# A change to a kernel

A Trainium2 kernel in Tile. Each change is traced through the code before it is run; then its result is given, and at the end why.

## The inputs

From the reference program:

~~~python
D_MODEL = 1024
BATCH = 1
SEQ = 512
DEPTH = 1
MLA_HEADS = 4
QK_NOPE_DIM = 64
QK_ROPE_DIM = 32
V_HEAD_DIM = 64
Q_RANK = D_MODEL // 4
KV_RANK = D_MODEL // 8
ROPE_BASE = 10000.0
Q_BLOCK = 128
SG_GROUPS = 4
SG_WIDTH = D_MODEL // 4
SG_CHUNK = 128
CONV_WIDTH = D_MODEL // 4
CONV_K = 3
POOL_WINDOWS = (2, 4, 8, 16)
POOL_WIDTH = D_MODEL // 4
POOL_GROUP = POOL_WIDTH // 4
N_BRANCH = 4
D_FF = 4 * D_MODEL
EPS = 1e-6
N_IN = Q_RANK + KV_RANK + QK_ROPE_DIM + 2 * SG_WIDTH + 3 * CONV_WIDTH + POOL_WIDTH + N_BRANCH * D_MODEL
kernel_name = 'hybrid_gated_mla_sgmlp_conv_pool_block'
_first_inputs = setup_inputs
_narrow_inputs = setup_inputs
~~~

The reference program's inputs, by name, type and shape:

~~~text
x: float32 [1, 512, 1024]
positions: int32 [1, 512]
norm_mix_pre: float32 [1, 1024]
w_in: float32 [1, 1024, 6048]
gate_b: float32 [1, 4096]
q_norm: float32 [1, 256]
w_uq: float32 [1, 256, 384]
kv_norm: float32 [1, 128]
w_ukv: float32 [1, 128, 512]
w_br_mla: float32 [1, 256, 1024]
sg_ln_g: float32 [1, 256]
sg_ln_b: float32 [1, 256]
sg_w: float32 [1, 4, 128, 128]
sg_b: float32 [1, 4, 128]
w_br_sg: float32 [1, 256, 1024]
conv_w: float32 [1, 3, 256]
w_br_conv: float32 [1, 256, 1024]
pool_w: float32 [1, 4, 64, 64]
pool_scale: float32 [1, 256]
w_br_pool: float32 [1, 256, 1024]
w_out: float32 [1, 1024, 1024]
norm_mix_post: float32 [1, 1024]
norm_ffn_pre: float32 [1, 1024]
w_ff1: float32 [1, 1024, 4096]
w_ff2: float32 [1, 4096, 1024]
norm_ffn_post: float32 [1, 1024]
~~~

## The kernel

This version passes the check below.

~~~python
import math
from contextlib import ExitStack
import numpy as np
import concourse.bass as bass
import concourse.tile as tile
from concourse import mybir
from concourse.masks import make_identity
F32 = mybir.dt.float32
F32R = mybir.dt.float32r
I32 = mybir.dt.int32
AF = mybir.ActivationFunctionType
ALU = mybir.AluOpType
AX = mybir.AxisListType
PSUM = bass.MemoryType.PSUM
P = 128
S = 512
NT = S // P
D = 1024
KD = D // P
H = 4
DN, DR, DV = 64, 32, 64
DQ = DN + DR
QR, KVR = 256, 128
NA = QR + KVR + DR
SGW = 256
DFF = 4096
NFF = DFF // P
EPS = 1e-6
WINDOWS = (2, 4, 8, 16)
WARM = 8
TWO_PI = 2.0 * math.pi
def _pieces(v, bits):
    out = []
    for b in bits:
        if b is None or v == 0.0:
            out.append(float(np.float32(v)))
            v = 0.0
            continue
        m, e = math.frexp(v)
        c = math.ldexp(round(math.ldexp(m, b)), e - b)
        out.append(c)
        v -= c
    return out
def _centred(v):
    return v - TWO_PI * round(v / TWO_PI)
_C0 = dict(gpre=KD, invf=16)
_C1 = dict(gateb=32, qn=2, kvn=1, convw=6, pscale=2, invw=2, invc=32, sgb=256, lng=256, lnb=256, sgw=512)
def _cols(spec):
    at, o = {}, 0
    for k, n in spec.items():
        at[k] = (o, o + n)
        o += n
    return at, o
C0, NC0 = _cols(_C0)
C1, NC1 = _cols(_C1)
LINE = 64
def lines(n):
    return -(-n // LINE) * LINE
def build(ctx, tc, d, out):
    nc = tc.nc
    DVE, POOL = nc.vector, nc.gpsimd
    class InOrder:
        def __init__(self, engine, on):
            self.engine, self.on = engine, on
        def __getattr__(self, name):
            op = getattr(self.engine, name)
            def issue(*a, **k):
                ins = op(*a, **k)
                if self.on:
                    tc.keep_in_program_order(ins)
                return ins
            return issue
    PE, ACT = InOrder(nc.tensor, True), InOrder(nc.scalar, False)
    def f(t):
        return t.bitcast(F32)
    const = ctx.enter_context(tc.tile_pool(name="const", bufs=1))
    wp = ctx.enter_context(tc.tile_pool(name="wp", bufs=1))
    def load(src, n=1024):
        raw = wp.tile([P, 1024], F32, tag="raw", name="raw", bufs=3)
        nc.sync.dma_start(raw[:, :n], src)
        return raw
    def split_w(raw, n=1024):
        hi = wp.tile([P, 1024], F32R, tag="wh", name="wh", bufs=5)
        lo = wp.tile([P, 1024], F32R, tag="wl", name="wl", bufs=5)
        ACT.copy(hi[:, :n], raw[:, :n])
        DVE.tensor_tensor(lo[:, :n], raw[:, :n], f(hi)[:, :n], ALU.subtract)
        return hi, lo
    def weights(src, n=1024):
        return split_w(load(src, n), n)
    def mm3(ps, lhs, rhs, start, stop, more=False):
        k = dict(skip_group_check=more)
        PE.matmul(ps, lhs[0], rhs[0], start=start, stop=False, **k)
        PE.matmul(ps, lhs[0], rhs[1], start=False, stop=False, **k)
        PE.matmul(ps, lhs[1], rhs[0], start=False, stop=stop, **k)
    def sl(pair, *ix):
        return pair[0][ix], pair[1][ix]
    def rsqrt(dst, src, n):
        POOL.tensor_tensor(dst, src, nhalf[:, :n], ALU.pow)
    c0 = const.tile([P, NC0], F32, name="c0")
    pos = const.tile([P, NT], I32, name="pos")
    POOL.dma_start(pos, d["pos"])
    ident = const.tile([P, P], F32, name="ident")
    make_identity(nc, ident)
    ones = const.tile([P, P], F32, name="ones")
    POOL.memset(ones, 1.0)
    nhalf = const.tile([P, 8], F32, name="nhalf")
    POOL.memset(nhalf, -0.5)
    warm = const.tile([P, P], F32, name="warm")
    DVE.memset(warm, 0.0)
    const.tile([P, 16], F32, name="fill")
    act0 = const.tile([P, 1], F32, name="act0")
    ACT.copy(act0, warm[:, :1])
    mask = const.tile([P, P], F32, name="mask")
    POOL.memset(mask, 0.0)
    POOL.affine_select(out=mask, in_=mask, compare_op=ALU.is_ge, fill=-3.0e38, base=0,
                       pattern=[[-1, P]], channel_multiplier=1)
    def k0(n):
        return c0[:, C0[n][0]:C0[n][1]]
    def k1(n):
        return c1[:, C1[n][0]:C1[n][1]]
    s1 = ctx.enter_context(ExitStack())
    zp = s1.enter_context(tc.tile_pool(name="zp", bufs=1))
    outs = s1.enter_context(tc.tile_pool(name="outs", bufs=1))
    gp = s1.enter_context(tc.tile_pool(name="gp", bufs=1))
    mm = ctx.enter_context(tc.tile_pool(name="mm", bufs=8, space=PSUM))
    def bank(name):
        return mm.tile([P, 512], F32, tag="mm", name=name)
    ps = bank("warm")
    for _ in range(WARM):
        PE.matmul(ps[:, :P], warm, warm, start=True, stop=True)
    zh = zp.tile([P, KD, S], F32R, name="zh")
    zl = zp.tile([P, KD, S], F32R, name="zl")
    z = (zh, zl)
    rbc = zp.tile([P, S], F32, name="rbc")
    rx = zp.tile([P, lines(NT)], F32, name="rx")[:, :NT]
    cs = zp.tile([P, 2, NT, 16], F32, name="cs")
    c1 = zp.tile([P, lines(NC1)], F32, name="c1")[:, :NC1]
    def halves(name):
        return [outs.tile([P, 2, S], F32R, name=f"{name}{c}") for c in "hl"]
    aT, bT, cT, dT = halves("a"), halves("b"), halves("c"), halves("d")
    s2 = ExitStack()
    st = s2.enter_context(tc.tile_pool(name="st", bufs=1, reuse_waits="tile"))
    groups = ((0, 1), (1, 2), (2, 4), (4, 6), (6, 8))
    xts, was = [], []
    for a, b in groups:
        xt = st.tile([P, 2, S], F32, tag="xT", name="xT", bufs=4)
        if a == 0:
            nc.sync.dma_start(xt[:, 0, :S // 2], d["xT"][:, 0, :S // 2])
            nc.sync.dma_start(c0, d["c0"])
        else:
            nc.sync.dma_start(xt[:, :b - a, :], d["xT"][:, a:b, :])
        xts.append(xt)
        wa = st.tile([P, 2, NA], F32, tag="wA", name="wA", bufs=3)
        nc.sync.dma_start(wa[:, :b - a, :], d["wA"][:, a:b, :])
        was.append(wa)
        if a == 0:
            nc.sync.dma_start(xt[:, 0, S // 2:], d["xT"][:, 0, S // 2:])
    wv = [load(d["wV"][i]) for i in range(2)]
    wah = st.tile([P, KD, NA], F32R, name="wah")
    wal = st.tile([P, KD, NA], F32R, name="wal")
    cos, sin = cs[:, 0], cs[:, 1]
    def rope_tables():
        n2, n1 = 2.0 ** 22, 2.0 ** 11
        c_a, c_b, c_c = _pieces(TWO_PI, (12, 12, None))
        ph = _pieces(_centred(n2), (11, 11, None))
        th = _pieces(_centred(n1), (11, 11, None))
        def small(name, dt=F32):
            return st.tile([P, NT, 16], dt, name=name)
        posf = st.tile([P, NT], F32, name="posf")
        DVE.tensor_copy(posf, pos)
        ang, ii = small("ang"), small("ii", I32)
        kn, km, kk_, sres, lres = small("kn"), small("km"), small("kk"), small("sres"), small("lres")
        DVE.tensor_tensor(ang, posf.unsqueeze(2).broadcast_to([P, NT, 16]),
                          k0("invf").unsqueeze(1).broadcast_to([P, NT, 16]), ALU.mult)
        def rint(dst, src, scale):
            DVE.tensor_scalar(ii, src, scale, None, ALU.mult)
            DVE.tensor_copy(dst, ii)
        def fma(dst, a, c, b):
            DVE.scalar_tensor_tensor(dst, a, c, b, ALU.mult, ALU.add)
        rint(kn, ang, 1.0 / n2)
        fma(ang, kn, -n2, ang)
        rint(km, ang, 1.0 / n1)
        fma(lres, km, -n1, ang)
        DVE.tensor_scalar(sres, km, th[0], None, ALU.mult)
        fma(sres, kn, ph[0], sres)
        rint(kk_, sres, 1.0 / TWO_PI)
        fma(sres, kk_, -c_a, sres)
        fma(sres, kk_, -c_b, sres)
        fma(sres, km, th[1], sres)
        fma(sres, kn, ph[1], sres)
        fma(sres, kk_, -c_c, sres)
        fma(sres, km, th[2], sres)
        fma(sres, kn, ph[2], sres)
        rint(kk_, lres, 1.0 / TWO_PI)
        fma(lres, kk_, -c_a, lres)
        fma(lres, kk_, -c_b, lres)
        fma(lres, kk_, -c_c, lres)
        DVE.tensor_tensor(sres, sres, lres, ALU.add)
        rint(kk_, sres, 1.0 / TWO_PI)
        fma(sres, kk_, -c_a, sres)
        fma(sres, kk_, -c_b, sres)
        fma(sres, kk_, -c_c, sres)
        top = 3.1415925
        DVE.tensor_scalar(sres, sres, top, -top, ALU.min, ALU.max)
        DVE.scalar_tensor_tensor(lres, sres, -1.0, sres, ALU.mult, ALU.max)
        DVE.tensor_scalar(lres, lres, -1.0, 0.5 * math.pi, ALU.mult, ALU.add)
        return lres, sres
    psA = [bank("psA") for _ in range(NT)]
    for (a, b), xt, wa in zip(groups, xts, was):
        if a == 1:
            angles = rope_tables()
        for k in range(a, b):
            g = k0("gpre")[:, k:k + 1]
            if k == 0:
                DVE.tensor_copy(wah[:, k, :], wa[:, k - a, :])
            for c in (slice(0, S // 2), slice(S // 2, S)) if k == 0 else (slice(0, S),):
                ACT.activation(zh[:, k, c], xt[:, k - a, c], AF.Copy, scale=g)
                ins = DVE.scalar_tensor_tensor(zl[:, k, c], xt[:, k - a, c], g, f(zh)[:, k, c], ALU.mult, ALU.subtract)
                if k == 0:
                    tc.keep_in_program_order(ins)
            if k:
                ACT.copy(wah[:, k, :], wa[:, k - a, :])
            DVE.tensor_tensor(wal[:, k, :], wa[:, k - a, :], f(wah)[:, k, :], ALU.subtract)
            for i, (zz, ww) in enumerate(((zh, wah), (zl, wah), (zh, wal))):
                for t in range(NT):
                    PE.matmul(psA[t][:, :NA], zz[:, k, t * P:(t + 1) * P], ww[:, k, :],
                              start=k == 0 and i == 0, stop=k == KD - 1 and i == 2)
    wv = [split_w(w) for w in wv]
    ssx = st.tile([P, NT], F32, name="ssx")
    for t in range(NT):
        xk = st.tile([P, D], F32, tag="xk", name="xk", bufs=3)
        nc.sync.dma_start(xk, d["x"][t * P:(t + 1) * P, :])
        ACT.activation(xk, xk, AF.Square, accum_out=ssx[:, t:t + 1])
    ACT.on = True
    ACT.activation(cos, angles[0], AF.Sin)
    ACT.activation(sin, angles[1], AF.Sin)
    DVE.tensor_scalar(ssx, ssx, 1.0 / D, EPS, ALU.mult, ALU.add)
    rsqrt(rx, ssx, NT)
    dg = gp.tile([P, S], F32, tag="g", name="dg", bufs=6)
    for t in range(NT):
        DVE.tensor_scalar(dg[:, t * P:(t + 1) * P], ident, rx[:, t:t + 1], None, ALU.mult)
    nc.sync.dma_start(c1, d["c1"])
    s2.close()
    s3 = ExitStack()
    sp = s3.enter_context(tc.tile_pool(name="sp", bufs=1, reuse_waits="tile"))
    bp = s3.enter_context(tc.tile_pool(name="bp", bufs=1, reuse_waits="tile"))
    def split(dst, j, src):
        ACT.copy(dst[0][:, j, :], src)
        DVE.tensor_tensor(dst[1][:, j, :], src, f(dst[0])[:, j, :], ALU.subtract)
    ahead = {}
    def feature_block(name, i):
        w = ahead.pop((name, i), None) or weights(d[name][i])
        ps = bank("fb")
        for k in range(KD):
            mm3(ps, sl(w, slice(None), slice(k * P, (k + 1) * P)), sl(z, slice(None), k, slice(None)), k == 0, k == KD - 1)
        return ps
    def branches():
        gv = bp.tile([P, NT, SGW], F32, name="gv")
        mv = bp.tile([P, NT, 2], F32, name="mv")
        rv = bp.tile([P, NT], F32, name="rv")
        wsg = bp.tile([P, 4, P], F32, name="wsg")
        wpo = bp.tile([P, 2, P], F32, name="wpo")
        for t in range(NT):
            ps = bank("sgv")
            for k in range(KD):
                mm3(ps[:, :SGW], sl(z, slice(None), k, slice(t * P, (t + 1) * P)),
                    sl(wv[k // 4], slice(None), slice((k % 4) * SGW, (k % 4 + 1) * SGW)), k == 0, k == KD - 1)
            ACT.activation(gv[:, t, :], ps[:, :SGW], AF.Gelu_apprx_tanh, scale=rx[:, t:t + 1])
            bs = bp.tile([P, 6], F32, tag="bs", name="bs", bufs=2)
            DVE.bn_stats(bs, gv[:, t, :])
            DVE.bn_aggr(mv[:, t, :], bs)
            yield
        POOL.affine_select(out=wsg, in_=k1("sgw").rearrange("p (g t) -> p g t", g=4), compare_op=ALU.is_ge,
                           fill=0.0, base=0, pattern=[[0, 4], [1, P]], channel_multiplier=-1)
        POOL.memset(wpo, 0.0)
        for g in range(4):
            o = (g % 2) * 64
            nc.sync.dma_start(wpo[o:o + 64, g // 2, o:o + 64], d["wpool"][g])
        def scaled(dst, i):
            DVE.tensor_tensor(dst, feature_block("wF", i), rbc, ALU.mult)
        def tmp(name, n=S):
            return bp.tile([P, 528], F32, tag=name, name=name)[:, :n]
        us_ = []
        for j in range(2):
            u = bp.tile([P, S], F32, tag="po", name="gu", bufs=2)
            scaled(u, j)
            ACT.activation(u, u, AF.Gelu_apprx_tanh)
            us_.append(u)
            yield
            if j:
                continue
            DVE.tensor_scalar(rv, mv[:, :, 1], EPS, None, ALU.add)
            rsqrt(rv, rv, NT)
            for t in range(NT):
                DVE.tensor_scalar(gv[:, t, :], gv[:, t, :], mv[:, t, 0:1], rv[:, t:t + 1], ALU.subtract, ALU.mult)
                DVE.tensor_tensor(gv[:, t, :], gv[:, t, :], k1("lng"), ALU.mult)
                DVE.tensor_tensor(gv[:, t, :], gv[:, t, :], k1("lnb"), ALU.add)
        def spatial():
            for j in range(2):
                ps = bank("sg")
                for n in range(NT):
                    for gg in range(2):
                        g = 2 * j + gg
                        PE.matmul(ps[gg * 64:(gg + 1) * 64, n * P:(n + 1) * P], gv[:, n, g * 64:(g + 1) * 64], wsg[:, g, :],
                                  start=True, stop=True)
                s = tmp("s")
                DVE.tensor_tensor(s.rearrange("p (n t) -> p n t", n=NT), ps.rearrange("p (n t) -> p n t", n=NT),
                                  k1("sgb")[:, j * P:(j + 1) * P].unsqueeze(1).broadcast_to([P, NT, P]), ALU.add)
                DVE.tensor_tensor(s, us_[j], s, ALU.mult)
                split(bT, j, s)
        def mix(j, po):
            ps = bank("pm")
            PE.matmul(ps, wpo[:, j, :], po, start=True, stop=True)
            sc = k1("pscale")[:, j:j + 1]
            ACT.activation(dT[0][:, j, :], ps, AF.Copy, scale=sc)
            DVE.scalar_tensor_tensor(dT[1][:, j, :], ps, sc, f(dT[0])[:, j, :], ALU.mult, ALU.subtract)
        pooled = []
        for j in range(2):
            pp = tmp("zc", S + 16)
            POOL.memset(pp[:, :16], 0.0)
            scaled(pp[:, 16:], 8 + j)
            if j == 0:
                spatial()
            src, sums, w = pp, [], 1
            while w < WINDOWS[2 * j + 1]:
                dst = tmp(("u", "s")[len(sums) % 2], S + 16)
                a = 2 * w - 1
                DVE.tensor_tensor(dst[:, a:], src[:, a:], src[:, a - w:S + 16 - w], ALU.add)
                sums.append(dst)
                src, w = dst, 2 * w
            po = bp.tile([P, S], F32, tag="po", name="po", bufs=2)
            for gg in range(2):
                r = slice(gg * 64, (gg + 1) * 64)
                sw = sums[-2 + gg]
                DVE.scalar_tensor_tensor(po[r], sw[r, 16:], k1("invw")[r, j:j + 1], pp[r, 16:], ALU.mult, ALU.subtract)
                DVE.tensor_tensor(po[r, :16], sw[r, 16:32], k1("invc")[r, j * 16:(j + 1) * 16], ALU.mult)
                DVE.tensor_tensor(po[r, :16], po[r, :16], pp[r, 16:32], ALU.subtract)
            pooled.append(po)
            yield
        cw = k1("convw")
        for j in range(2):
            zc = tmp("zc", S + 2)
            xin, y = tmp("u"), tmp("s")
            POOL.memset(zc[:, :2], 0.0)
            scaled(xin, 2 + 3 * j)
            yield
            scaled(zc[:, 2:], 3 + 3 * j)
            mix(j, pooled[j])
            DVE.tensor_tensor(zc[:, 2:], zc[:, 2:], xin, ALU.mult)
            DVE.tensor_scalar(y, zc[:, 0:S], cw[:, j * 3:j * 3 + 1], None, ALU.mult)
            for k in (1, 2):
                DVE.scalar_tensor_tensor(y, zc[:, k:k + S], cw[:, j * 3 + k:j * 3 + k + 1], y, ALU.mult, ALU.add)
            yield
            bg = tmp("u")
            scaled(bg, 4 + 3 * j)
            DVE.tensor_tensor(y, y, bg, ALU.mult)
            split(cT, j, y)
            yield
    def gate(b, i):
        ps = feature_block("wG", 4 * b + i)
        g = gp.tile([P, S], F32, tag="g", name="g", bufs=6)
        DVE.tensor_tensor(g, ps, rbc, ALU.mult)
        return g
    gates = []
    def merge(b):
        for i, g in enumerate(gates):
            ACT.activation(g, g, AF.Sigmoid, bias=k1("gateb")[:, i * 8 + b:i * 8 + b + 1])
        w = weights(d["wB"][b])
        prev = None
        for i, br in ((1, bT), (2, cT), (3, dT), (0, aT)):
            g = gates[i]
            ps = bank("y")
            for k in range(2):
                mm3(ps, sl(w, slice(None), slice((2 * i + k) * P, (2 * i + k + 1) * P)),
                    sl(br, slice(None), k, slice(None)), k == 0, k == 1)
            DVE.tensor_tensor(g, g, ps, ALU.mult)
            if prev is not None:
                DVE.tensor_tensor(g, g, prev, ALU.add)
            prev = g
        ACT.copy(mh[:, b, :], prev)
        DVE.tensor_tensor(ml[:, b, :], prev, f(mh)[:, b, :], ALU.subtract)
        gates.clear()
    others = branches()
    done = object()
    def other():
        if next(others, done) is done and len(gates) < 4:
            gates.append(gate(0, len(gates)))
    s3a = ExitStack()
    ap_ = s3a.enter_context(tc.tile_pool(name="ap", bufs=1, reuse_waits="tile"))
    cA = ap_.tile([P, NT, NA], F32, name="cA")
    ssc = ap_.tile([P, 2, NT], F32, name="ssc")
    rc = ap_.tile([P, 2, NT], F32, name="rc")
    sq = ap_.tile([P, QR], F32, name="sq")
    for t in range(NT):
        ACT.activation(sq, psA[t][:, :QR], AF.Square, accum_out=ssc[:, 0, t:t + 1])
        ACT.activation(sq[:, :KVR], psA[t][:, QR:QR + KVR], AF.Square, accum_out=ssc[:, 1, t:t + 1])
    ahead["wF", 0] = weights(d["wF"][0])
    wq = weights(d["uq"], 2 * H * DQ)
    wk = weights(d["ukv"], H * (DN + DV))
    DVE.tensor_tensor(rc[:, 0], rx, rx, ALU.mult)
    for j, n in enumerate((QR, KVR)):
        DVE.tensor_tensor(ssc[:, j], ssc[:, j], rc[:, 0], ALU.mult)
        DVE.tensor_scalar(ssc[:, j], ssc[:, j], 1.0 / n, EPS, ALU.mult, ALU.add)
    rsqrt(rc.rearrange("p a t -> p (a t)"), ssc.rearrange("p a t -> p (a t)"), 2 * NT)
    for j in range(2):
        DVE.tensor_tensor(rc[:, j], rc[:, j], rx, ALU.mult)
    for t in range(NT):
        ACT.activation(cA[:, t, :QR], psA[t][:, :QR], AF.Copy, scale=rc[:, 0, t:t + 1])
        DVE.tensor_scalar(cA[:, t, QR:QR + KVR], psA[t][:, QR:QR + KVR], rc[:, 1, t:t + 1], None, ALU.mult)
        DVE.tensor_scalar(cA[:, t, QR + KVR:], psA[t][:, QR + KVR:NA], rx[:, t:t + 1], None, ALU.mult)
    def rope(x1, x2, cos, sin, tmp):
        a, b, c, e = tmp
        DVE.tensor_tensor(a, x1, cos, ALU.mult)
        DVE.tensor_tensor(b, x2, sin, ALU.mult)
        DVE.tensor_tensor(c, x2, cos, ALU.mult)
        DVE.tensor_tensor(e, x1, sin, ALU.mult)
        DVE.tensor_tensor(x1, a, b, ALU.subtract)
        DVE.tensor_tensor(x2, c, e, ALU.add)
    def rtmp():
        return [ap_.tile([P, 4, 16], F32, tag=f"rt{j}", name=f"rt{j}", bufs=2) for j in range(4)]
    rope(cA[:, :, NA - 32:NA - 16], cA[:, :, NA - 16:], cos, sin, rtmp())
    other()
    other()
    psr = bank("psr")
    for t in range(NT):
        PE.matmul(psr[:, t * P:(t + 1) * P], ones, dg[:, t * P:(t + 1) * P], start=True, stop=True)
    DVE.tensor_copy(rbc, psr)
    other()
    other()
    def transposed(dst, src, scale):
        ps = bank("tr")
        for t in range(NT):
            PE.transpose(ps[:, t * P:(t + 1) * P], src(t), ident)
        ACT.activation(dst[0], ps, AF.Copy, scale=scale)
        DVE.scalar_tensor_tensor(dst[1], ps, scale, f(dst[0]), ALU.mult, ALU.subtract)
    cq, ck = cT, sl(dT, slice(None), 0, slice(None))
    for j in range(2):
        transposed(sl(cq, slice(None), j, slice(None)), lambda t: cA[:, t, j * P:(j + 1) * P], k1("qn")[:, j:j + 1])
    transposed(ck, lambda t: cA[:, t, QR:QR + P], k1("kvn"))
    qT = [[sp.tile([DQ, S], F32R, name=f"q{c}{h}") for c in "hl"] for h in range(H)]
    kT = [[sp.tile([DQ, S], F32R, name=f"k{c}{h}") for c in "hl"] for h in range(H)]
    def split_rows(dst, rows, src):
        ACT.copy(dst[0][rows, :], src)
        DVE.tensor_tensor(dst[1][rows, :], src, f(dst[0])[rows, :], ALU.subtract)
    v = sp.tile([P, NT, H * DV], F32, name="v")
    ACT.on = False
    other()
    ps = bank("kr")
    for t in range(NT):
        PE.transpose(ps[:DQ, t * P:(t + 1) * P], cA[:, t, NA - DQ:], ident)
    for h in range(H):
        split_rows(kT[h], slice(DN, DQ), ps[DN:DQ, :])
    q = ap_.tile([P, NT, H * DQ], F32, name="q")
    qr = q[:, :, H * DN:].rearrange("p t (h e) -> p t h e", h=H)
    for t in range(NT):
        ps = bank("q")
        for k in range(2):
            mm3(ps[:, :H * DQ], sl(cq, slice(None), k, slice(t * P, (t + 1) * P)),
                sl(wq, slice(None), slice(k * H * DQ, (k + 1) * H * DQ)), k == 0, k == 1)
        ACT.copy(q[:, t], ps[:, :H * DQ])
        rope(qr[:, t, :, :16], qr[:, t, :, 16:],
             cos[:, t].unsqueeze(1).broadcast_to([P, H, 16]), sin[:, t].unsqueeze(1).broadcast_to([P, H, 16]), rtmp())
    for j in range(2):
        ps = bank("kn")
        mm3(ps, sl(wk, slice(None), slice(j * P, (j + 1) * P)), ck, True, True)
        split_rows(kT[2 * j], slice(0, DN), ps[:DN, :])
        split_rows(kT[2 * j + 1], slice(0, DN), ps[DN:, :])
    for t in range(NT):
        ps = bank("v")
        mm3(ps[:, :H * DV], sl(ck, slice(None), slice(t * P, (t + 1) * P)), sl(wk, slice(None), slice(H * DN, 512)), True, True)
        ACT.copy(v[:, t, :], ps[:, :H * DV])
    other()
    for j in range(3):
        ps = bank("qT")
        for t in range(NT):
            PE.transpose(ps[:, t * P:(t + 1) * P], q[:, t, j * P:(j + 1) * P], ident)
        if j < 2:
            split_rows(qT[2 * j], slice(0, DN), ps[:DN, :])
            split_rows(qT[2 * j + 1], slice(0, DN), ps[DN:, :])
        else:
            for h in range(H):
                split_rows(qT[h], slice(DN, DQ), ps[h * DR:(h + 1) * DR, :])
    other()
    s3a.close()
    scale = DQ ** -0.5
    s3c = ExitStack()
    tp = s3c.enter_context(tc.tile_pool(name="tp", bufs=1, reuse_waits="tile"))
    po, sums, held = {}, {}, {}
    def scores(t, h):
        n = (t + 1) * P
        if h == 0:
            sums[t] = tp.tile([P, H], F32, tag="sums", name="sums", bufs=2)
        ps = bank("s")
        wide = max(n, 2 * P)
        mm3(ps[:, :wide], sl(qT[h], slice(None), slice(t * P, n)), sl(kT[h], slice(None), slice(0, wide)), True, True)
        DVE.tensor_tensor(ps[:, t * P:n], ps[:, t * P:n], mask, ALU.add)
        m = tp.tile([P, 2], F32, tag="m", name="m", bufs=3)
        DVE.reduce_max(m[:, 0:1], ps[:, :n], axis=AX.X)
        DVE.tensor_scalar(m[:, 1:2], m[:, 0:1], -scale, None, ALU.mult)
        p = tp.tile([P, S], F32, tag="p", name="p", bufs=3)
        ACT.activation(p[:, :n], ps[:, :n], AF.Exp, bias=m[:, 1:2], scale=scale, accum_out=sums[t][:, h:h + 1])
        held[t, h] = p
    def turn(t, h):
        p, n = held.pop((t, h)), (t + 1) * P
        ps = bank("pT")
        for j in range(t + 1):
            PE.transpose(ps[:, j * P:(j + 1) * P], p[:, j * P:(j + 1) * P], ident)
        pT = tp.tile([P, S], F32, tag="pT", name="pT", bufs=3)
        ACT.copy(pT[:, :n], ps[:, :n])
        held[t, h] = pT
    def values(t, h):
        pT = held.pop((t, h))
        if h == 0:
            po[t] = bank("po")
        for j in range(t + 1):
            PE.matmul(po[t][:, h * DV:(h + 1) * DV], pT[:, j * P:(j + 1) * P], v[:, j, h * DV:(h + 1) * DV],
                      start=j == 0, stop=j == t)
        if h == H - 1:
            r = tp.tile([P, H], F32, tag="rs", name="rs", bufs=2)
            DVE.reciprocal(r, sums[t])
            o = tp.tile([P, H, DV], F32, tag="o", name="o", bufs=2)
            DVE.tensor_tensor(o, po[t][:, :H * DV].rearrange("p (h e) -> p h e", h=H),
                              r.unsqueeze(2).broadcast_to([P, H, DV]), ALU.mult)
            held[t] = o
    def heads(t):
        o = held.pop(t).rearrange("p h e -> p (h e)")
        ps = bank("oT")
        for j in range(2):
            PE.transpose(ps[:, j * P:(j + 1) * P], o[:, j * P:(j + 1) * P], ident)
        src = ps[:, :2 * P].rearrange("p (j q) -> p j q", j=2)
        dst = sl(aT, slice(None), slice(None), slice(t * P, (t + 1) * P))
        ACT.copy(dst[0], src)
        DVE.tensor_tensor(dst[1], src, f(aT[0])[:, :, t * P:(t + 1) * P], ALU.subtract)
    steps = [(t, h) for t in reversed(range(NT)) for h in range(H)]
    for i in range(len(steps) + 6):
        if i < len(steps):
            scores(*steps[i])
        if i % 2 == 0:
            other()
        if 0 <= i - 2 < len(steps):
            turn(*steps[i - 2])
        if 0 <= i - 4 < len(steps):
            values(*steps[i - 4])
        if 0 <= i - 6 < len(steps) and steps[i - 6][1] == H - 1:
            heads(steps[i - 6][0])
    for _ in others:
        pass
    s3c.close()
    s3.close()
    right = dict(side="right")
    TOP = 20
    xp = ctx.enter_context(tc.tile_pool(name="xp", bufs=1, reuse_waits="tile", **right))
    x1 = xp.tile([P, NT, D], F32, name="x1")
    r2 = xp.tile([P, TOP], F32, name="r2")[:, :NT]
    mp = ctx.enter_context(ExitStack())
    mpool = mp.enter_context(tc.tile_pool(name="mp", bufs=1, reuse_waits="tile", **right))
    mh = mpool.tile([P, KD, S], F32R, name="mh")
    ml = mpool.tile([P, KD, S], F32R, name="ml")
    mT = (mh, ml)
    gmix = mpool.tile([P, D], F32, name="gmix")
    gffn = mpool.tile([P, D], F32, name="gffn")
    for b in range(KD):
        while len(gates) < 4:
            gates.append(gate(b, len(gates)))
        merge(b)
    nc.sync.dma_start(gmix, d["gmix"].partition_broadcast(P))
    nc.sync.dma_start(gffn, d["gffn"].partition_broadcast(P))
    for t in range(NT):
        nc.sync.dma_start(x1[:, t, :], d["x"][t * P:(t + 1) * P, :])
    s1.close()
    HK, HS = KD // 2, S // 2
    hs = ExitStack()
    hp_ = hs.enter_context(tc.tile_pool(name="hp", bufs=1, reuse_waits="tile"))
    hp_.tile([P, 8], F32, name="shift")
    hh_ = hp_.tile([P, KD, S], F32R, name="hh")
    hl_ = hp_.tile([P, KD, S], F32R, name="hl")
    h2 = (hh_, hl_)
    hsum = [hp_.tile([P, 3, HK, HS], F32R, name=f"hs{c}") for c in "hl"]
    ws = ExitStack()
    wk_ = ws.enter_context(tc.tile_pool(name="wk", bufs=1, reuse_waits="tile"))
    yg = wk_.tile([P, NT, D], F32, name="yg")
    stt = wk_.tile([P, NT, 4], F32, name="stt")
    def norm_scale(dst, tmp, a, b):
        DVE.tensor_scalar(tmp, b, a, 1.0 / D, ALU.add, ALU.mult)
        rsqrt(dst, tmp, 1)
    def ff1(j, w, ps, lo, hi):
        for k in range(KD):
            mm3(ps[:, lo:hi], sl(w, slice(None), slice(k * P, (k + 1) * P)), sl(h2, slice(None), k, slice(lo, hi)),
                k == 0, k == KD - 1)
    def turn_h(t):
        pts = []
        for j in range(2):
            pt = bank("tr2").rearrange("p (k q) -> p k q", k=4)
            for k in range(4):
                PE.transpose(pt[:, k, :], yg[:, t, (4 * j + k) * P:(4 * j + k + 1) * P], ident)
            dst = sl(h2, slice(None), slice(4 * j, 4 * j + 4), slice(t * P, (t + 1) * P))
            ACT.copy(dst[0], pt)
            DVE.tensor_tensor(dst[1], pt, f(hh_)[:, 4 * j:4 * j + 4, t * P:(t + 1) * P], ALU.subtract)
            pts.append(pt)
        if t >= NT // 2:
            r = slice((t - NT // 2) * P, (t - NT // 2 + 1) * P)
            v = wk_.tile([P, 3, HK, P], F32, tag="sv", name="sv", bufs=2)
            v1, v2, v3 = (v[:, c] for c in range(3))
            DVE.tensor_tensor(v3, f(hh_)[:, :HK, r], pts[0], ALU.subtract)
            DVE.tensor_tensor(v3, v3, f(hl_)[:, :HK, r], ALU.add)
            DVE.tensor_copy(v1, pts[0])
            DVE.tensor_tensor(v1, v1, pts[1], ALU.add)
            DVE.tensor_tensor(v2, pts[1], v3, ALU.subtract)
            for c in (slice(0, 1), slice(1, 3)):
                ACT.copy(hsum[0][:, c, :, r], v[:, c])
                DVE.tensor_tensor(hsum[1][:, c, :, r], v[:, c], f(hsum[0])[:, c, :, r], ALU.subtract)
        sq = wk_.tile([P, D], F32, tag="sq", name="sq", bufs=2)
        ACT.activation(sq, x1[:, t, :], AF.Square, accum_out=stt[:, t, 3:4])
        DVE.tensor_scalar(stt[:, t, 3:4], stt[:, t, 3:4], 1.0 / D, EPS, ALU.mult, ALU.add)
        DVE.reciprocal(r2[:, t:t + 1], stt[:, t, 3:4])
    for hf in range(2):
        wo = [weights(d["wO"][hf, c]) for c in range(4)]
        for t in range(NT):
            ps = bank("wo")
            for k in range(KD):
                mm3(ps, sl(mT, slice(None), k, slice(t * P, (t + 1) * P)),
                    sl(wo[k // 2], slice(None), slice((k % 2) * 512, (k % 2 + 1) * 512)), k == 0, k == KD - 1)
            cols = slice(hf * 512, (hf + 1) * 512)
            sq = wk_.tile([P, D], F32, tag="sq", name="sq", bufs=2)
            ACT.activation(sq[:, :512], ps, AF.Square, accum_out=stt[:, t, hf:hf + 1])
            DVE.tensor_tensor(yg[:, t, cols], ps, gmix[:, cols], ALU.mult)
            if hf == 0:
                DVE.tensor_scalar(stt[:, t, 0:1], stt[:, t, 0:1], D * EPS, None, ALU.add)
                continue
            if t:
                turn_h(t - 1)
            norm_scale(stt[:, t, 2:3], stt[:, t, 3:4], stt[:, t, 0:1], stt[:, t, 1:2])
            for c in (slice(0, 512), slice(512, D)):
                DVE.scalar_tensor_tensor(x1[:, t, c], yg[:, t, c], stt[:, t, 2:3], x1[:, t, c], ALU.mult, ALU.add)
                DVE.tensor_tensor(yg[:, t, c], x1[:, t, c], gffn[:, c], ALU.mult)
    EARLY = 4
    early = []
    for j in range(EARLY):
        if j == EARLY - 1:
            turn_h(NT - 1)
        w, ps = weights(d["w1"][j]), bank("z")
        ff1(j, w, ps, 0, HS)
        early.append((j, w, ps))
    ws.close()
    mp.close()
    up = ctx.enter_context(tc.tile_pool(name="up", bufs=1, reuse_waits="tile", **right))
    u = [up.tile([P, S], F32, name=f"u{j}") for j in range(NFF)]
    sst = up.tile([P, 64], F32, name="sst")[:, :4 * NT].rearrange("p (t c) -> p t c", c=4)
    us = ctx.enter_context(tc.tile_pool(name="us", bufs=3, reuse_waits="tile", **right))
    acc = [bank("acc") for _ in range(NT)]
    pend = []
    def usplit(j):
        uh = us.tile([P, S], F32R, tag="uh", name="uh")
        ul = us.tile([P, S], F32R, tag="ul", name="ul")
        ACT.copy(uh, u[j])
        DVE.tensor_tensor(ul, u[j], f(uh), ALU.subtract)
        return uh, ul
    def ff2(dst, j, w, us_, t, first=0, last=NFF - 1):
        mm3(dst[t], sl(us_, slice(None), slice(t * P, (t + 1) * P)), sl(w, slice(None), slice((j % 2) * 512, (j % 2 + 1) * 512)),
            j == first, j == last)
    w2 = {}
    def second():
        j, us_ = pend.pop(0)
        if j % 2 == 0:
            w2[0] = weights(d["w2"][0, j // 2])
        for t in range(NT):
            ff2(acc, j, w2[0], us_, t)
    def finish(j):
        ACT.activation(u[j], u[j], AF.Relu)
        ACT.activation(u[j], u[j], AF.Square)
        pend.append((j, usplit(j)))
    s4 = [x.rearrange("p (k t) -> p k t", k=2) for x in u[-2:]]
    for k, x in zip((0, 2), s4):
        a, b = slice(HK + k, HK + k + 2), slice(k, k + 2)
        DVE.tensor_tensor(x, f(hh_)[:, a, :HS], f(hsum[0])[:, 1, b], ALU.subtract)
        DVE.tensor_tensor(x, x, f(hl_)[:, a, :HS], ALU.add)
        DVE.tensor_tensor(x, x, f(hsum[1])[:, 1, b], ALU.subtract)
    for j, w, ps in early:
        ff1(j, w, ps, HS, S)
        ACT.activation(u[j], ps, AF.Relu)
        ACT.activation(u[j], u[j], AF.Square)
        pend.append((j, usplit(j)))
        if j:
            second()
    for k, x in zip((0, 2), s4):
        q = sl(h2, slice(None), slice(k, k + 2), slice(HS, S))
        ACT.copy(q[0], x)
        DVE.tensor_tensor(q[1], x, f(q[0]), ALU.subtract)
    A11, A12, A22, S4 = (sl(h2, slice(None), k, t) for k, t in
                         ((slice(0, HK), slice(0, HS)), (slice(HK, KD), slice(0, HS)), (slice(HK, KD), slice(HS, S)),
                          (slice(0, HK), slice(HS, S))))
    S1, S2, S3 = (sl(hsum, slice(None), c) for c in range(3))
    fx = hs.enter_context(tc.tile_pool(name="fx", bufs=1, reuse_waits="tile"))
    B1, B2 = slice(0, 512), slice(512, 1024)
    def small():
        return fx.tile([P, HS], F32, tag="x", name="x", bufs=5)
    def part(ps, w, at, a, first):
        for k in range(HK):
            mm3(ps[:, :HS], sl(w, slice(None), slice(at + k * P, at + (k + 1) * P)), sl(a, slice(None), k),
                first and k == 0, k == HK - 1, not first)
    for j in range(EARLY, NFF, 2):
        g, h = u[j], u[j + 1]
        left, rght = load(d["w1"][j]), load(d["w1"][j + 1])
        w = split_w(left)
        w22 = split_w(rght[:, B2], 512)
        DVE.tensor_tensor(left[:, B1], rght[:, B1], left[:, B1], ALU.subtract)
        DVE.tensor_tensor(rght[:, B1], rght[:, B2], rght[:, B1], ALU.subtract)
        DVE.tensor_tensor(rght[:, B2], rght[:, B2], left[:, B1], ALU.subtract)
        DVE.tensor_tensor(left[:, B2], left[:, B2], rght[:, B2], ALU.subtract)
        wl = split_w(left)
        wr = split_w(rght)
        pa, pb = bank("pa"), bank("pb")
        part(pa, w, 0, A11, True)
        x1_ = small()
        ACT.copy(x1_, pa[:, :HS])
        part(pb, w, 512, A12, True)
        DVE.tensor_tensor(g[:, :HS], pb[:, :HS], x1_, ALU.add)
        pc = bank("pc")
        part(pc, wl, 0, S1, True)
        x5 = small()
        ACT.copy(x5, pc[:, :HS])
        part(pa, wr, 512, S2, False)
        x2 = small()
        ACT.copy(x2, pa[:, :HS])
        pd = bank("pd")
        part(pd, wl, 512, A22, True)
        second()
        part(pc, w22, 0, S4, False)
        DVE.tensor_tensor(h[:, :HS], pc[:, :HS], x2, ALU.add)
        part(pa, wr, 0, S3, False)
        x3 = small()
        ACT.copy(x3, pa[:, :HS])
        DVE.tensor_tensor(g[:, HS:], pd[:, :HS], x3, ALU.add)
        DVE.tensor_tensor(h[:, HS:], x3, x5, ALU.add)
        while len(pend) > 0:
            second()
        finish(j)
        finish(j + 1)
    while pend:
        second()
    hs.close()
    lp = ctx.enter_context(tc.tile_pool(name="lp", bufs=1, reuse_waits="tile"))
    gpost = lp.tile([P, D], F32, name="gpost")
    nc.sync.dma_start(gpost, d["gpost"].partition_broadcast(P))
    fo = lp.tile([P, NT, 512], F32, name="fo")
    for t in range(NT):
        sq = lp.tile([P, S], F32, tag="r", name="r", bufs=2)
        ACT.activation(sq, acc[t], AF.Square, scale=r2[:, t:t + 1], accum_out=sst[:, t, 0:1])
        DVE.tensor_scalar(sst[:, t, 0:1], sst[:, t, 0:1], D * EPS, None, ALU.add)
        DVE.scalar_tensor_tensor(fo[:, t, :], acc[t], r2[:, t:t + 1], gpost[:, :512], ALU.mult, ALU.mult)
    acc2 = [bank("acc2") for _ in range(NT)]
    LAST = 6
    held = []
    for j in range(NFF):
        if j % 2 == 0:
            w = weights(d["w2"][1, j // 2])
        us_ = usplit(j) if j < NFF - LAST else None
        if us_ is None:
            uh = lp.tile([P, S], F32R, name=f"luh{j}")
            ul = lp.tile([P, S], F32R, name=f"lul{j}")
            ACT.copy(uh, u[j])
            DVE.tensor_tensor(ul, u[j], f(uh), ALU.subtract)
            held.append((j, w, (uh, ul)))
        else:
            for t in range(NT):
                ff2(acc2, j, w, us_, t)
    for t in range(NT):
        for j, w, us_ in held:
            ff2(acc2, j, w, us_, t)
        sq = lp.tile([P, S], F32, tag="r", name="r", bufs=2)
        f2 = lp.tile([P, D], F32, tag="f2", name="f2", bufs=2)
        ACT.activation(sq, acc2[t], AF.Square, scale=r2[:, t:t + 1], accum_out=sst[:, t, 1:2])
        norm_scale(sst[:, t, 2:3], sst[:, t, 3:4], sst[:, t, 0:1], sst[:, t, 1:2])
        DVE.scalar_tensor_tensor(f2[:, 512:], acc2[t], r2[:, t:t + 1], gpost[:, 512:], ALU.mult, ALU.mult)
        DVE.scalar_tensor_tensor(f2[:, :512], fo[:, t, :], sst[:, t, 2:3], x1[:, t, :512], ALU.mult, ALU.add)
        nc.sync.dma_start(out[t * P:(t + 1) * P, :512], f2[:, :512])
        DVE.scalar_tensor_tensor(f2[:, 512:], f2[:, 512:], sst[:, t, 2:3], x1[:, t, 512:], ALU.mult, ALU.add)
        nc.sync.dma_start(out[t * P:(t + 1) * P, 512:], f2[:, 512:])
def layout(i):
    a = {k: np.asarray(v)[0] for k, v in i.items()}
    x = a["x"]
    wi = a["w_in"]
    o = np.cumsum([0, QR, KVR, DR, SGW, SGW, 256, 256, 256, 256])
    c = lambda v: np.ascontiguousarray(v)
    def kp(w):
        return w.reshape(-1, P, w.shape[1]).transpose(1, 0, 2)
    def blocks(w):
        k, n = w.shape
        return w.reshape(k // P, P, n // P, P).transpose(2, 1, 0, 3).reshape(n // P, P, -1)
    def pairs(w):
        k = w.shape[0]
        return c(w.reshape(k // 256, 2, P, 2, 512).transpose(3, 0, 2, 1, 4).reshape(2, k // 256, P, 1024))
    col = lambda v: v.reshape(-1, P).T
    every = lambda v: np.broadcast_to(v.reshape(1, -1), (P, v.size))
    g = {}
    g["xT"] = c(kp(x.T))
    g["x"] = c(x)
    g["pos"] = c(a["positions"].reshape(NT, P).T)
    g["wA"] = c(kp(wi[:, :NA]))
    g["wV"] = c(kp(wi[:, o[4]:o[5]]).reshape(P, 2, 1024).transpose(1, 0, 2))
    wx, wb, wc = (blocks(wi[:, o[n]:o[n + 1]]) for n in (5, 6, 7))
    g["wF"] = c(np.stack([*blocks(wi[:, o[3]:o[4]]), wx[0], wc[0], wb[0], wx[1], wc[1], wb[1], *blocks(wi[:, o[8]:o[9]])]))
    gb = blocks(wi[:, o[9]:]).reshape(4, 8, P, 1024).transpose(1, 0, 2, 3)
    g["wG"] = c(gb.reshape(32, P, 1024))
    br = np.concatenate([a["w_br_mla"], a["w_br_sg"], a["w_br_conv"], a["w_br_pool"]], 0)
    g["wB"] = c(blocks(br))
    uq = a["w_uq"].reshape(QR, H, DQ)
    g["uq"] = c(kp(np.concatenate([uq[:, :, :DN].reshape(QR, -1), uq[:, :, DN:].reshape(QR, -1)], 1)).reshape(P, -1))
    ukv = a["w_ukv"].reshape(KVR, H, DN + DV)
    g["ukv"] = c(np.concatenate([ukv[:, :, :DN].reshape(KVR, -1), ukv[:, :, DN:].reshape(KVR, -1)], 1))
    g["wpool"] = c(a["pool_w"])
    g["wO"] = pairs(a["w_out"])
    g["w1"] = c(blocks(a["w_ff1"]))
    g["w2"] = pairs(a["w_ff2"])
    for n, k in (("gmix", "norm_mix_post"), ("gffn", "norm_ffn_pre"), ("gpost", "norm_ffn_post")):
        g[n] = c(a[k])
    invf = (np.float32(10000.0) ** (-np.arange(0, DR, 2, dtype=np.float32) / np.float32(DR))).astype(np.float32)
    win = np.repeat(np.array(WINDOWS, np.float32), 64)
    cnt = np.minimum(np.arange(1, 17, dtype=np.float32)[None, :], win[:, None])
    g["c0"] = c(np.concatenate([col(a["norm_mix_pre"]), every(invf)], 1).astype(np.float32))
    parts = dict(
        gateb=col(a["gate_b"]), qn=col(a["q_norm"]), kvn=col(a["kv_norm"]),
        convw=a["conv_w"].reshape(3, 2, P).transpose(2, 1, 0).reshape(P, 6),
        pscale=col(a["pool_scale"]), invw=col(np.float32(1) / win),
        invc=(np.float32(1) / cnt).reshape(2, P, 16).transpose(1, 0, 2).reshape(P, 32),
        sgb=np.repeat(a["sg_b"].reshape(2, 2, 1, P), 64, axis=2).reshape(2, P, P).transpose(1, 0, 2).reshape(P, 256),
        lng=every(a["sg_ln_g"]), lnb=every(a["sg_ln_b"]),
        sgw=a["sg_w"].transpose(2, 0, 1).reshape(P, 512),
    )
    g["c1"] = c(np.concatenate([parts[k] for k in _C1], 1))
    return g
def kernel(**inputs):
    import concourse.bacc as bacc
    from concourse.bass_utils import run_bass_kernel_spmd
    arrays = layout(inputs)
    nc = bacc.Bacc("TRN2", target_bir_lowering=False, num_devices=1)
    d = {k: nc.dram_tensor(f"in_{k}", v.shape, mybir.dt.from_np(v.dtype), kind="ExternalInput").ap()
         for k, v in arrays.items()}
    out = nc.dram_tensor("out", (S, D), F32, kind="ExternalOutput").ap()
    with tile.TileContext(nc) as tc, ExitStack() as ctx:
        build(ctx, tc, d, out)
    r = run_bass_kernel_spmd(nc, [{f"in_{k}": v for k, v in arrays.items()}], core_ids=[0])
    return np.asarray(r.results[0]["out"]).reshape(1, S, D)
~~~

## The check

Each version is built for the chip and then run in the instruction-level simulator with its race detector on. The run must end, and the outputs must be finite and agree with the reference within bounds. A version can fail by a data race, a semaphore race, a deadlock, NaN or inf, wrong values, a read of memory that it has not written, or a refusal by the build. The simulator fills memory that was never written with NaN and refuses most reads of bytes that still belong to an earlier tile. Tile gives a tile its slot at its first write; tiles of one tag take their slots in the order in which the code first writes them, while other ready work may be reordered; a deadlock over slots is found when the kernel is built. The race detector takes semaphore waits and drains, with what follows from them, as order. Queue order serves between TensorE's matmuls and transposes, except in the row-tile case below; on another engine it does not order a compute instruction's write after an earlier compute instruction's read, whatever the distance. It also counts as data races, when nothing orders them, two engines on one PSUM bank and 32-partition quadrant, reads included; two matmuls from different row tiles of one tiling mode into one bank and quadrant; and two Pool instructions in which different Q7 cores both read or both write the same 16 partitions, the cores being counted from each operand's start partition. A wait on an engine's compute instruction covers its earlier compute instructions. Most reads of SBUF or PSUM bytes last written under another tensor's name are refused, padding included.

## Change 1, to the kernel above

~~~diff
--- before.py
+++ after.py
@@ -580,6 +580,8 @@
     wk_ = ws.enter_context(tc.tile_pool(name="wk", bufs=1, reuse_waits="tile"))
     yg = wk_.tile([P, NT, D], F32, name="yg")
     stt = wk_.tile([P, NT, 4], F32, name="stt")
+    lower = wk_.tile([P, KD, HS], F32, name="lower")
+    v1, v2, v3 = [wk_.tile([P, HK, HS], F32, name=f"v{c}") for c in range(1, 4)]
     def norm_scale(dst, tmp, a, b):
         DVE.tensor_scalar(tmp, b, a, 1.0 / D, ALU.add, ALU.mult)
         rsqrt(dst, tmp, 1)
@@ -598,17 +600,8 @@
             DVE.tensor_tensor(dst[1], pt, f(hh_)[:, 4 * j:4 * j + 4, t * P:(t + 1) * P], ALU.subtract)
             pts.append(pt)
         if t >= NT // 2:
-            r = slice((t - NT // 2) * P, (t - NT // 2 + 1) * P)
-            v = wk_.tile([P, 3, HK, P], F32, tag="sv", name="sv", bufs=2)
-            v1, v2, v3 = (v[:, c] for c in range(3))
-            DVE.tensor_tensor(v3, f(hh_)[:, :HK, r], pts[0], ALU.subtract)
-            DVE.tensor_tensor(v3, v3, f(hl_)[:, :HK, r], ALU.add)
-            DVE.tensor_copy(v1, pts[0])
-            DVE.tensor_tensor(v1, v1, pts[1], ALU.add)
-            DVE.tensor_tensor(v2, pts[1], v3, ALU.subtract)
-            for c in (slice(0, 1), slice(1, 3)):
-                ACT.copy(hsum[0][:, c, :, r], v[:, c])
-                DVE.tensor_tensor(hsum[1][:, c, :, r], v[:, c], f(hsum[0])[:, c, :, r], ALU.subtract)
+            for j, pt in enumerate(pts):
+                ACT.copy(lower[:, 4 * j:4 * j + 4, (t - NT // 2) * P:(t - NT // 2 + 1) * P], pt)
         sq = wk_.tile([P, D], F32, tag="sq", name="sq", bufs=2)
         ACT.activation(sq, x1[:, t, :], AF.Square, accum_out=stt[:, t, 3:4])
         DVE.tensor_scalar(stt[:, t, 3:4], stt[:, t, 3:4], 1.0 / D, EPS, ALU.mult, ALU.add)
@@ -641,10 +634,22 @@
         w, ps = weights(d["w1"][j]), bank("z")
         ff1(j, w, ps, 0, HS)
         early.append((j, w, ps))
+    def halve(c, v):
+        ACT.copy(hsum[0][:, c], v)
+        DVE.tensor_tensor(hsum[1][:, c], v, f(hsum[0])[:, c], ALU.subtract)
+    DVE.tensor_tensor(v1, lower[:, :HK], lower[:, HK:], ALU.add)
+    halve(0, v1)
+    DVE.tensor_tensor(v3, f(hh_)[:, :HK, :HS], lower[:, :HK], ALU.subtract)
+    DVE.tensor_tensor(v3, v3, f(hl_)[:, :HK, :HS], ALU.add)
+    DVE.tensor_tensor(v2, lower[:, HK:], v3, ALU.subtract)
+    halve(1, v2)
+    halve(2, v3)
+    DVE.tensor_tensor(v1, f(hh_)[:, HK:, :HS], v2, ALU.subtract)
+    DVE.tensor_tensor(v1, v1, f(hl_)[:, HK:, :HS], ALU.add)
     ws.close()
     mp.close()
     up = ctx.enter_context(tc.tile_pool(name="up", bufs=1, reuse_waits="tile", **right))
-    u = [up.tile([P, S], F32, name=f"u{j}") for j in range(NFF)]
+    u = [up.tile([P, S], F32, name=f"u{j}") for j in reversed(range(NFF))][::-1]
     sst = up.tile([P, 64], F32, name="sst")[:, :4 * NT].rearrange("p (t c) -> p t c", c=4)
     us = ctx.enter_context(tc.tile_pool(name="us", bufs=3, reuse_waits="tile", **right))
     acc = [bank("acc") for _ in range(NT)]
@@ -669,12 +674,6 @@
         ACT.activation(u[j], u[j], AF.Relu)
         ACT.activation(u[j], u[j], AF.Square)
         pend.append((j, usplit(j)))
-    s4 = [x.rearrange("p (k t) -> p k t", k=2) for x in u[-2:]]
-    for k, x in zip((0, 2), s4):
-        a, b = slice(HK + k, HK + k + 2), slice(k, k + 2)
-        DVE.tensor_tensor(x, f(hh_)[:, a, :HS], f(hsum[0])[:, 1, b], ALU.subtract)
-        DVE.tensor_tensor(x, x, f(hl_)[:, a, :HS], ALU.add)
-        DVE.tensor_tensor(x, x, f(hsum[1])[:, 1, b], ALU.subtract)
     for j, w, ps in early:
         ff1(j, w, ps, HS, S)
         ACT.activation(u[j], ps, AF.Relu)
@@ -682,10 +681,9 @@
         pend.append((j, usplit(j)))
         if j:
             second()
-    for k, x in zip((0, 2), s4):
-        q = sl(h2, slice(None), slice(k, k + 2), slice(HS, S))
-        ACT.copy(q[0], x)
-        DVE.tensor_tensor(q[1], x, f(q[0]), ALU.subtract)
+    A21 = sl(h2, slice(None), slice(0, HK), slice(HS, S))
+    ACT.copy(A21[0], v1)
+    DVE.tensor_tensor(A21[1], v1, f(A21[0]), ALU.subtract)
     A11, A12, A22, S4 = (sl(h2, slice(None), k, t) for k, t in
                          ((slice(0, HK), slice(0, HS)), (slice(HK, KD), slice(0, HS)), (slice(HK, KD), slice(HS, S)),
                           (slice(0, HK), slice(HS, S))))
@@ -732,10 +730,16 @@
         ACT.copy(x3, pa[:, :HS])
         DVE.tensor_tensor(g[:, HS:], pd[:, :HS], x3, ALU.add)
         DVE.tensor_tensor(h[:, HS:], x3, x5, ALU.add)
-        while len(pend) > 0:
+        while pend:
             second()
+        if j == NFF - 2:
+            ahead_u = usplit(0)
         finish(j)
         finish(j + 1)
+    acc2 = [bank("acc2") for _ in range(NT)]
+    w = weights(d["w2"][1, 0])
+    for t in range(NT):
+        ff2(acc2, 0, w, ahead_u, t)
     while pend:
         second()
     hs.close()
@@ -748,10 +752,9 @@
         ACT.activation(sq, acc[t], AF.Square, scale=r2[:, t:t + 1], accum_out=sst[:, t, 0:1])
         DVE.tensor_scalar(sst[:, t, 0:1], sst[:, t, 0:1], D * EPS, None, ALU.add)
         DVE.scalar_tensor_tensor(fo[:, t, :], acc[t], r2[:, t:t + 1], gpost[:, :512], ALU.mult, ALU.mult)
-    acc2 = [bank("acc2") for _ in range(NT)]
     LAST = 6
     held = []
-    for j in range(NFF):
+    for j in range(1, NFF):
         if j % 2 == 0:
             w = weights(d["w2"][1, j // 2])
         us_ = usplit(j) if j < NFF - LAST else None
~~~

### Trace

1. Hunks in order.
- `wk_` gains `lower` [P,8,256] and `v1, v2, v3` [P,4,256] each, fp32.
- `turn_h` loses the `sv` tile (two slots) and the writes of `hsum`; it copies both PSUM transposes into `lower` for t = 2 and 3.
- After the `early` loop, `halve` fills `hsum[0..1]`, and `v1` is then reused for the fourth sum.
- `up` creates the 32 `u` tiles in reversed order.
- The `s4` block on `u[-2:]` goes; `A21` is filled from `v1` after the second `early` loop.
- `ahead_u = usplit(0)` is taken at j = 30; four `acc2` banks and `w2[1,0]` move ahead of the last `second()` calls; the last loop starts at 1.

2. Does `lower` get every column before the sums read it? t = 2 writes columns 0:128 and t = 3 writes 128:256, for k = 0..3 from `pts[0]` and 4..7 from `pts[1]`. `turn_h(2)` runs when hf = 1, t = 3, and `turn_h(NT - 1)` runs at j = 3 of the early loop. The first reader, `DVE.tensor_tensor(v1, lower[:, :HK], lower[:, HK:], ALU.add)`, stands after that loop. All 256 columns are covered. ScalarE reading PSUM and writing fp32 to SBUF is legal.

3. Are the sums the same? Old: v3 = A11 − A21, v1 = A21 + A22, v2 = A22 − v3, S4 = A12 − v2. New: `v3` = hh − lower[:HK] + hl, `v2` = lower[HK:] − v3, and `v1` = hh[HK:] − v2 + hl. `halve(0, v1)` reads `v1` before the rewrite, a tracked write after read. The algebra agrees, and the last version differs only by not subtracting the rounded split. Values hold as far as these lines go.

4. Do the operands fit their shapes? `hsum[0][:, c]` is [P,4,256], matching `v`. `f(hh_)[:, :HK, :HS]` is [P,4,256]. `A21[0]` is `hh_[:, 0:4, 256:512]`, [P,4,256]. The early loop's `ff1(j, w, ps, HS, S)` reads those columns first, and the copies are issued after; that order is a tracked dependence. Shapes close.

5. Does the space hold while `wk_` is live? The live pools then are `const`, `wp`, `hp`, `wk` on one side and `xp`, `mp` on the other; `s1` was closed just above `HK, HS`. Bytes per partition, small tiles rounded to 32:
- `const`: c0 96, pos 32, ident 512, ones 512, nhalf 32, warm 512, fill 64, act0 32, mask 512 = 2304.
- `wp`: raw 3 × 4096 = 12288, wh 5 × 4096 = 20480, wl 20480 = 53248.
- `hp`: shift 32, hh 16384, hl 16384, hsum 2 × 3·4·256·4 = 24576; total 57376.
- `xp`: x1 16384, r2 96 = 16480.
- `mp`: mh 16384, ml 16384, gmix 4096, gffn 4096 = 40960.
- `wk` before: yg 16384, stt 64, sq 2 × 4096 = 8192, sv 2 × 6144 = 12288; 36928.
- `wk` after: yg 16384, stt 64, sq 8192, lower 8·256·4 = 8192, v1..v3 3 × 4096 = 12288; 45120.

Without `wk`: 2304 + 53248 + 57376 + 16480 + 40960 = 170368. Before: 207296. After: 215488.

6. What is the limit? The Trainium skill's SBUF page gives 224 KiB active per partition less 16 KiB of descriptor scratch, about 208 KiB, or 212992 bytes. The new total is 2496 bytes over; the old one was 5696 under. Rounding of small tiles moves this by under 100 bytes and cannot close 2496.

7. Is 212992 the working limit of this builder, as a cross-check on the passing code? The late phase of the passing code holds 2304 + 53248 + 57376 + fx 5120 + up 65792 (32 × 2048 + 256) + us 12288 + xp 16480 = 212608, only 384 below. So the passing code presses on that limit without crossing it, which agrees with the page. The word "about" on the page leaves a small doubt only.

8. Could tiles of `wk_` or `mp` share bytes, so that the sum is less? `lower`, `v1`, `v2`, `v3`, `yg` carry distinct names, hence distinct tags with one slot each. `mp.close()` comes after `ws.close()`, so `mh`, `ml`, `gmix` and `gffn` still hold their places. Nothing in the printed lines overlaps them. The pool does not fit.

9. Suppose it did fit: is `v1` still alive at its last read? `ws.close()` precedes `up`, `us` and the early loop, and `ACT.copy(A21[0], v1)` stands after that loop. Placed from the two ends in the order of declaration, `wk_` would begin at 112928 and `v1` near 137568..141664 (yg 16384, stt 64, lower 8192 before it). `up` would run from 196512 down to 130720 with `u0` low in it because of the reversal; sst holds 130720..130976, and u3 lies at 137120..139168. So `u3`, written in the early loop, lies on bytes of `v1`, whose last read stands after that loop. Even with another placement, the read is of a tile whose pool has been closed. That is a second doubt, and it lies behind the build's space check.

10. The `u` reversal with `[::-1]` keeps `u[j]` named `u{j}`; only addresses move. The dropped `s4` used `u[30]` and `u[31]` early; both are now first written at j = 30 by `g` and `h`. Nothing reads them before.

11. Does the moved `acc2` starve PSUM? `acc` has four banks and `acc2` takes the other four once the pa..pd tiles of j = 30 are released; their last readers are the DVE adds ahead. Then `second()` uses only `acc`. Eight banks serve.

12. Do the `us` and weight slots hold? Before `ahead_u`, `while pend` has emptied the list; then `usplit(0)`, `finish(30)`, `finish(31)` make three pairs, and bufs is 3. `w2[1,0]` stays held through j = 1 while `second()` at j = 30 takes one more of five wh/wl slots. `ff2(acc2, 0, ...)` carries first = 0, so it starts the group, and j = 31 stops it. No slot cycle appears.

13. Weighing: the `wk_` overflow is certain on every schedule and is met when the kernel is built, so it ranks first. The doubt over the late read of `v1` would follow if space were found. Forecast: the build refuses the kernel for lack of SBUF space, by about 2.4 KiB per partition.

Verdict before the run: the build refuses it (chance of passing: 4 in 100).

### Result

The version was refused by the build.

~~~text
ValueError: Not enough space for pool "wk" with 44.0625 kb per partition, max_allocated=0 in MemoryType.SB. There was 41.46875 kb per partition left
  Pool allocated at kernel.py:580
  line 843, in kernel: with tile.TileContext(nc) as tc, ExitStack() as ctx:
~~~

## Trying a fix

Steps 5 and 6 found this: `wk` is step 5's 45120 bytes (44.0625 kb), against 42464 left (41.46875 kb), 2656 short. A repair must save that and, for step 9's late read, keep `v1` in a pool open until `A21` is filled.

~~~diff
--- before.py
+++ after.py
@@ -577,4 +577,7 @@
     h2 = (hh_, hl_)
     hsum = [hp_.tile([P, 3, HK, HS], F32R, name=f"hs{c}") for c in "hl"]
+    vs = ExitStack()
+    vp = vs.enter_context(tc.tile_pool(name="vp", bufs=1, reuse_waits="tile"))
+    v1 = vp.tile([P, HK, HS], F32, name="v1")
     ws = ExitStack()
     wk_ = ws.enter_context(tc.tile_pool(name="wk", bufs=1, reuse_waits="tile"))
@@ -582,5 +585,5 @@
     stt = wk_.tile([P, NT, 4], F32, name="stt")
     lower = wk_.tile([P, KD, HS], F32, name="lower")
-    v1, v2, v3 = [wk_.tile([P, HK, HS], F32, name=f"v{c}") for c in range(1, 4)]
+    v3, v2 = lower[:, :HK], lower[:, HK:]
     def norm_scale(dst, tmp, a, b):
         DVE.tensor_scalar(tmp, b, a, 1.0 / D, ALU.add, ALU.mult)
@@ -685,4 +688,5 @@
     ACT.copy(A21[0], v1)
     DVE.tensor_tensor(A21[1], v1, f(A21[0]), ALU.subtract)
+    vs.close()
     A11, A12, A22, S4 = (sl(h2, slice(None), k, t) for k, t in
                          ((slice(0, HK), slice(0, HS)), (slice(HK, KD), slice(0, HS)), (slice(HK, KD), slice(HS, S)),
~~~

`wk` falls to 32832 bytes and `vp` takes 4096: 36928 together, under 42464. Each half of `lower` is overwritten elementwise only after `v1` has taken their sum. `vp` outlives `ws` and closes before `fx` opens, so the early phase holds 211584 by step 7's figures, less than the 212608 already accepted. The remaining risk is an ordering fault from the moved `u` tiles or from `acc2`; steps 11 and 12 make that small. Chance of passing: 85 in 100.

The patched version passed the check.

The run confirms that the patched version fits and that `v1` in `vp` serves the check; it was not run on a chip. For the check, the patch cures the overflow. It gives up separate storage for `v2` and `v3`, which overwrite `lower`. "A repair must save that and [...] keep `v1` in a pool open" is too strong: the sum could go into `u[-2:]`, as before the change. No run tested step 9's late read alone.

## Why change 1 failed

The build checks the pool `wk` as a whole: all its tags, each times its `bufs`, must fit in the bytes that the other open pools leave. The message gives the whole pool's size and the bytes left, and step 5's sum of tags times `bufs` equals that size; the Trainium skill's SBUF page gives only about 208 KiB usable. Before the change the pool had 5536 bytes to spare. Dropping `sv` returns 12288, but `lower` and the three sums take 20480.

On a chip. The build refuses this version, so no program exists and nothing reaches a chip.

The trace in hindsight. Steps 5 and 6 decided it.

Step 6, "2496 bytes over": it is 2656. "5696 under" becomes 5536. Step 13, "about 2.4 KiB": 2.59. The gap of 160 bytes lies in the limit or the other pools; the message does not say which. Step 7, "only 384 below", shares it: at most 224, unless the gap lies in `mp`. Step 11, "their last readers are the DVE adds": `pa` is last read by `ACT.copy(x3, pa[:, :HS])`.

Step 9 rests on guessed placement and on what the builder does with a closed pool's tile; not run. The patched version lacks that late read from a closed pool: `vs.close()` follows the last read of `v1`. Its retained `acc2` and `ahead_u` passed, which bears out the conclusions of steps 11 and 12 for the simulator.

To carry over. When a change adds or enlarges tiles in an SBUF pool, add up every tag's largest tile times its `bufs` and compare the sum with what the other pools open at that moment leave.
